# A change to a kernel

A Trainium2 kernel in Tile. Each change is traced through the code before it is run; then its result is given, and at the end why.

## The inputs

From the reference program:

~~~python
D_MODEL = 1024
BATCH = 1
SEQ = 1024
DEPTH = 2
CHUNK = 64
D_MIX = D_MODEL
EPS = 1e-6
LRU_WIDTH = 3 * D_MIX // 8
LRU_HEAD_DIM = 64
LRU_HEADS = LRU_WIDTH // LRU_HEAD_DIM
CONV_WIDTH = 4
LRU_C = 8.0
MLA_HEADS = 6
MLA_NOPE = 64
MLA_ROPE = 32
MLA_V = 64
MLA_WIDTH = MLA_HEADS * MLA_V
Q_RANK = 192
KV_RANK = 128
ROPE_THETA = 10000.0
Q_BLOCK = 128
SGU_WIDTH = D_MIX - LRU_WIDTH - MLA_WIDTH
SGU_GROUPS = 4
SGU_GROUP_DIM = SGU_WIDTH // SGU_GROUPS
SGU_BLOCK = 128
IN_SPLITS = (LRU_WIDTH, LRU_WIDTH,
             Q_RANK, KV_RANK, MLA_ROPE, MLA_WIDTH,
             SGU_WIDTH, SGU_WIDTH, SGU_WIDTH)
D_IN = sum(IN_SPLITS)
kernel_name = "hybrid_rglru_mla_sgu_sandwich"
_drawn_inputs = setup_inputs
def setup_inputs(seed: int = 0) -> dict:
    key = jax.random.key(seed)
    ks = jax.random.split(key, 24)
    f32 = jnp.float32
    def nrm(k, shape, scale):
        return jax.random.normal(k, shape, f32) * scale
    def gain(k, shape):
        return 1.0 + 0.05 * jax.random.normal(k, shape, f32)
    x = jax.random.normal(ks[0], (BATCH, SEQ, D_MODEL), f32)
    offset = jax.random.randint(ks[1], (BATCH, 1), 0, 4096, dtype=jnp.int32)
    positions = (offset + jnp.arange(SEQ, dtype=jnp.int32)[None, :]).astype(jnp.int32)
    a0 = jax.random.uniform(ks[2], (DEPTH, LRU_WIDTH), f32, minval=0.9, maxval=0.999)
    s0 = a0 ** (1.0 / LRU_C)
    lru_lambda = jnp.log(s0) - jnp.log1p(-s0)
    return {
        "x": x,
        "positions": positions,
        "pre_norm_g": gain(ks[3], (DEPTH, D_MODEL)),
        "w_in": nrm(ks[4], (DEPTH, D_MODEL, D_IN), D_MODEL ** -0.5),
        "conv_w": nrm(ks[5], (DEPTH, CONV_WIDTH, LRU_WIDTH), CONV_WIDTH ** -0.5),
        "conv_b": nrm(ks[6], (DEPTH, LRU_WIDTH), 0.02),
        "lru_wa": nrm(ks[7], (DEPTH, LRU_HEADS, LRU_HEAD_DIM, LRU_HEAD_DIM), LRU_HEAD_DIM ** -0.5),
        "lru_ba": nrm(ks[8], (DEPTH, LRU_WIDTH), 0.1),
        "lru_wx": nrm(ks[9], (DEPTH, LRU_HEADS, LRU_HEAD_DIM, LRU_HEAD_DIM), LRU_HEAD_DIM ** -0.5),
        "lru_bx": nrm(ks[10], (DEPTH, LRU_WIDTH), 0.1),
        "lru_lambda": lru_lambda,
        "q_norm_g": gain(ks[11], (DEPTH, Q_RANK)),
        "w_uq": nrm(ks[12], (DEPTH, Q_RANK, MLA_HEADS * (MLA_NOPE + MLA_ROPE)), Q_RANK ** -0.5),
        "kv_norm_g": gain(ks[13], (DEPTH, KV_RANK)),
        "w_ukv": nrm(ks[14], (DEPTH, KV_RANK, MLA_HEADS * (MLA_NOPE + MLA_V)), KV_RANK ** -0.5),
        "sgu_norm_g": gain(ks[15], (DEPTH, SGU_WIDTH)),
        "sgu_norm_b": nrm(ks[16], (DEPTH, SGU_WIDTH), 0.02),
        "sgu_w": nrm(ks[17], (DEPTH, SGU_GROUPS, SGU_BLOCK, SGU_BLOCK), SGU_BLOCK ** -0.5),
        "sgu_b": gain(ks[18], (DEPTH, SGU_GROUPS, SGU_BLOCK)),
        "branch_norm_g": gain(ks[19], (DEPTH, D_MIX)),
        "w_out": nrm(ks[20], (DEPTH, D_MIX, D_MODEL), D_MIX ** -0.5),
        "post_norm_g": gain(ks[21], (DEPTH, D_MODEL)),
    }
def setup_inputs(seed=0):
    import zlib
    import numpy as np
    out = dict(_drawn_inputs(seed))
    spreads = {}
    factors = {'lru_ba': 3.51, 'sgu_norm_g': 3.577, 'sgu_norm_b': 8.0, 'sgu_b': 3.199}
    for name, (base, spread) in spreads.items():
        noise = np.random.default_rng([zlib.crc32(name.encode()), seed]).standard_normal(out[name].shape)
        drawn = base * np.exp(spread * noise) if base else spread * noise
        out[name] = __import__('jax').numpy.asarray(drawn.astype(out[name].dtype))
    for name, factor in factors.items():
        out[name] = (out[name] * factor).astype(out[name].dtype)
    return out
~~~

## The kernel

This version passes the check below. Parts that the changes do not touch are left out, as marked.

~~~python
import numpy as np
import concourse.bass as bass
import concourse.tile as tile
from concourse import mybir
from concourse.masks import make_identity
F32 = mybir.dt.float32
F32R = mybir.dt.float32r
BF16 = mybir.dt.bfloat16
I32 = mybir.dt.int32
AF = mybir.ActivationFunctionType
ALU = mybir.AluOpType
AX = mybir.AxisListType
T = 1024
D = 1024
NT = T // 128
DEPTH = 2
EPS = 1e-6
HEADS = 6
SCALE = float(np.float32(96.0) ** np.float32(-0.5))
C_XA, C_GA, C_LAT, C_GB, C_U, C_V, C_GC = 0, 384, 768, 1120, 1504, 1760, 2016
W_ROWS = (0, 128, 256, 768, 896, 384, 512, 640)
YA, YC, YB = 0, 3, 5
RSQ = -1.0 / 8192
TWO_PI = 2.0 * np.pi
EXP_C = (1.0, 0.5, 1.0 / 6, 1.0 / 24, 1.0 / 120, 1.0 / 720, 1.0 / 5040)
def _cut(value, lowest_bit):
    q = 2.0 ** lowest_bit
    return float(np.floor(value / q) * q)
NR, NF, NH = 33, 7, 3
W_ON_V = (C_U, C_GC)
Q_ON_V = ((0, 0), (0, 1), (1, 1), (4, 0))
Y_ON_V = (2, 4, 5, 6, 8, 9, 13, 14, 16, 19, 20, 21, 23)
WO_ON_V = (1, 4, 5)
EARLY = (20, 22)
class Slots:
    def __init__(self, pool, count, width, dt, name):
        self.free_list = [pool.tile([128, width], dt, name=f"{name}{i}") for i in range(count)]
        self.owner, self.retired = {}, []
    def take(self, shape):
        t = self.free_list.pop(0)
        if len(t.shape) == len(shape) == 3:
            self.owner[id(t)] = (t, t)
            return t
        n = 1
        for d in shape[1:]:
            n *= d
        v = t[:, 0:n]
        if len(shape) == 3:
            v = v.rearrange("p (a b) -> p a b", b=shape[2])
        elif len(shape) == 4:
            v = v.rearrange("p (a b c) -> p a b c", b=shape[2], c=shape[3])
        self.owner[id(v)] = (v, t)
        return v
    def give(self, v):
        t = self.owner.pop(id(v))[1]
        if not any(t is r for r in self.retired):
            self.free_list.append(t)
    def lend(self, t):
        self.retired = [r for r in self.retired if r is not t]
        self.free_list.append(t)
    def retire(self, t):
        self.retired.append(t)
        self.free_list = [r for r in self.free_list if r is not t]
    def idle(self, t):
        return not any(t is o for _, o in self.owner.values())
def trunk_kernel(tc, A, out):
    nc = tc.nc
    keep = tc.keep_in_program_order
    V, S_, G, PE = nc.vector, nc.scalar, nc.gpsimd, nc.tensor
    cst = tc.alloc_tile_pool(name="cst", bufs=1)
    dram = tc.alloc_tile_pool(name="dram", bufs=1, space=bass.MemoryType.DRAM)
    pps = tc.alloc_tile_pool(name="pps", bufs=1, space=bass.MemoryType.PSUM)
    banks = {"P2": [pps.tile([128, 1024], F32, name=f"pw{i}") for i in range(2)],
             "P1": [pps.tile([128, 512], F32, name=f"pa{i}") for i in range(4)]}
    banks["PF"] = [p[:, c:c + 512] for c in (0, 512) for p in banks["P2"]] + banks["P1"][2:]
    banks["PG"] = banks["P1"][0:2]
    banks["PT"] = banks["P1"][0:3]
    banks["PO"] = [banks["P1"][3][:, 0:256], banks["P1"][3][:, 256:512]]
    banks["PL"] = [banks["P2"][0][:, c:c + 512] for c in (0, 512)]
    banks["PM"] = [banks["P2"][1][:, c:c + 512] for c in (0, 512)]
    banks["PH"] = [p[:, c:c + 512] for c in (0, 512) for p in banks["P2"]]
    banks["PU"] = banks["P1"][2:]
    banks["P8"] = banks["PH"] + banks["P1"]
    banks["P0"] = banks["P1"] + banks["PH"]
    banks["PK"] = banks["PG"] + banks["PM"]
    turn = dict.fromkeys(banks, -1)
    def bank(kind):
        turn[kind] = (turn[kind] + 1) % len(banks[kind])
        return banks[kind][turn[kind]]
    ring = cst.tile([128, 48, 8], F32, name="ring")
    ring_at = [0]
    def SM(n):
        ring_at[0] = (ring_at[0] + 1) % 48
        return ring[:, ring_at[0], 0:n]
    def mm3(ps, sh, sl, mh, ml, start, stop):
        PE.matmul(ps, lhsT=sh, rhs=mh, start=start, stop=False)
        PE.matmul(ps, lhsT=sh, rhs=ml, start=False, stop=False)
        PE.matmul(ps, lhsT=sl, rhs=mh, start=False, stop=stop)
    def rsqrt(ms, n, out=None):
        x, y, u = SM(n), SM(n), SM(n)
        V.tensor_scalar(out=x, in0=ms, scalar1=EPS, scalar2=None, op0=ALU.add)
        V.tensor_scalar(out=y.bitcast(I32), in0=x.bitcast(I32), scalar1=-0.5,
                        scalar2=float(0x5F3759DF), op0=ALU.mult, op1=ALU.add)
        for c in (3.0, 12.0, 768.0):
            if n == 1:
                V.scalar_tensor_tensor(out=u, in0=y, scalar=x, in1=y, op0=ALU.mult, op1=ALU.mult)
            else:
                V.tensor_tensor(out=u, in0=y, in1=y, op=ALU.mult)
                V.tensor_tensor(out=u, in0=u, in1=x, op=ALU.mult)
            V.scalar_tensor_tensor(out=y, in0=u, scalar=c, in1=y, op0=ALU.subtract, op1=ALU.mult)
        if out is not None:
            V.tensor_scalar(out=out, in0=y, scalar1=RSQ, scalar2=None, op0=ALU.mult)
        return y
    ident = cst.tile([128, 128], F32, name="ident")
    make_identity(nc, ident)
    ones = cst.tile([128, 1], F32, name="ones")
    V.memset(ones, 1.0)
    Y = cst.tile([128, 8, T], F32, name="Y")
    MQ = cst.tile([128, T], F32, name="MQ")
    par = cst.tile([128, 80], F32, name="par")
    hb = cst.tile([128, 12], F32, name="hb")
    k2 = cst.tile([128, 6], F32, name="k2")
    m2k2 = cst.tile([128, 6], F32, name="m2k2")
    CK = cst.tile([128, NT, 16], F32, name="CK")
    SK = cst.tile([128, NT, 16], F32, name="SK")
    pg = cst.tile([128, DEPTH * 8], F32, name="pg")
    bst = cst.tile([128, NT, 6], F32, name="bst")
    mv = cst.tile([128, NT, 2], F32, name="mv")
    msa, msb, msc, ra, rc, rb = [cst.tile([128, NT], F32, name=s) for s in ("msa", "msb", "msc", "ra", "rc", "rb")]
    tails = cst.tile([128, 3, 4], F32, name="tails")
    rt = cst.tile([128, 2, 64], F32, name="rt")
    RS = Slots(cst, NR, 1024, F32R, "R")
    FS = Slots(cst, NF, 1024, F32, "F")
    HS = Slots(cst, NH, 512, F32, "H")
    YS = Slots(cst, 0, 1024, F32, "Y")
    yrow = [Y[:, r] for r in range(8)]
    yhalf = [Y[:, 2 * i:2 * i + 2, 0:512] for i in range(4)]
    x1_dram = dram.tile([T, D], F32, name="x1")
    def load_x(src, t):
        x = FS.take((128, 2, 512))
        nc.sync.dma_start(out=x, in_=src[t * 128:(t + 1) * 128, :].rearrange("p (a b) -> p a b", b=512))
        return x
    def load_bcast(src):
        g = FS.take((128, 2, 512))
        nc.sync.dma_start(out=g.rearrange("p a b -> p (a b)"), in_=src.partition_broadcast(128))
        V.tensor_scalar(out=g, in0=g, scalar1=RSQ, scalar2=None, op0=ALU.mult)
        return g
    def load_pre_gain():
        st = HS.take((128, 128))
        V.memset(st, 0.0)
        nc.sync.dma_start(out=st[0:DEPTH * 8, :], in_=A["pre_norm_g"].rearrange("l (k p) -> (l k) p", p=128))
        pp = bank("P1")
        PE.transpose(pp[:, 0:128], st, ident)
        V.tensor_copy(pg, pp[:, 0:DEPTH * 8])
        HS.give(st)
    def load_params():
        prow = HS.take((128, 128))
        V.memset(prow, 0.0)
        for r, n, src in (
            (0, 24, A["conv_w"].rearrange("l t (f p) -> (l t f) p", p=128)),
            (24, 6, A["conv_b"].rearrange("l (f p) -> (l f) p", p=128)),
            (30, 6, A["lru_ba"].rearrange("l (f p) -> (l f) p", p=128)),
            (36, 6, A["lru_bx"].rearrange("l (f p) -> (l f) p", p=128)),
            (42, 6, A["lru_lambda"].rearrange("l (f p) -> (l f) p", p=128)),
            (48, 16, A["branch_norm_g"].rearrange("l (f p) -> (l f) p", p=128)),
            (64, 8, A["sgu_b"].rearrange("l g p -> (l g) p")),
            (72, 2, A["q_norm_g"][:, 0:128]),
            (74, 2, A["kv_norm_g"]),
        ):
            nc.sync.dma_start(out=prow[r:r + n, :], in_=src)
        for d in (0, 64):
            nc.sync.dma_start(out=prow[76:78, d:d + 64], in_=A["q_norm_g"][:, 128:192])
        return prow
    def turn_params(prow):
        pp = bank("P1")
        keep(PE.transpose(pp[:, 0:128], prow, ident))
        keep(V.tensor_copy(par, pp[:, 0:80]))
        HS.give(prow)
    def softplus_consts():
        V.tensor_scalar(out=hb, in0=par[:, 30:42], scalar1=0.5, scalar2=None, op0=ALU.mult)
        lam = par[:, 42:48]
        n = 6
        ab, kf, r, p, e, z, w = [SM(n) for _ in range(7)]
        V.tensor_scalar(out=ab, in0=lam, scalar1=-1.0, scalar2=None, op0=ALU.mult)
        V.tensor_tensor(out=ab, in0=ab, in1=lam, op=ALU.min)
        V.tensor_scalar(out=ab, in0=ab, scalar1=-80.0, scalar2=None, op0=ALU.max)
        V.tensor_scalar(out=kf, in0=ab, scalar1=float(1 / np.log(2)), scalar2=None, op0=ALU.mult)
        V.tensor_scalar(out=kf, in0=kf, scalar1=12582912.0, scalar2=None, op0=ALU.add)
        V.tensor_scalar(out=kf, in0=kf, scalar1=-12582912.0, scalar2=None, op0=ALU.add)
        ln2h = _cut(np.log(2), -14)
        V.scalar_tensor_tensor(out=r, in0=kf, scalar=-ln2h, in1=ab, op0=ALU.mult, op1=ALU.add)
        V.scalar_tensor_tensor(out=r, in0=kf, scalar=-float(np.log(2) - ln2h), in1=r, op0=ALU.mult, op1=ALU.add)
        V.tensor_scalar(out=p, in0=r, scalar1=EXP_C[-1], scalar2=None, op0=ALU.mult)
        for c in EXP_C[-2::-1]:
            V.scalar_tensor_tensor(out=p, in0=p, scalar=c, in1=r, op0=ALU.add, op1=ALU.mult)
        V.tensor_scalar(out=p, in0=p, scalar1=1.0, scalar2=None, op0=ALU.add)
        V.tensor_scalar(out=kf, in0=kf, scalar1=127.0, scalar2=None, op0=ALU.add)
        V.tensor_scalar(out=e.bitcast(I32), in0=kf, scalar1=8388608.0, scalar2=None, op0=ALU.mult)
        V.tensor_tensor(out=e, in0=e, in1=p, op=ALU.mult)
        V.tensor_scalar(out=z, in0=e, scalar1=2.0, scalar2=None, op0=ALU.add)
        V.reciprocal(out=z, in_=z)
        V.tensor_tensor(out=z, in0=z, in1=e, op=ALU.mult)
        V.tensor_tensor(out=w, in0=z, in1=z, op=ALU.mult)
        V.tensor_scalar(out=p, in0=w, scalar1=1.0 / 17, scalar2=None, op0=ALU.mult)
        for c in (15, 13, 11, 9, 7, 5, 3):
            V.scalar_tensor_tensor(out=p, in0=p, scalar=1.0 / c, in1=w, op0=ALU.add, op1=ALU.mult)
        V.scalar_tensor_tensor(out=p, in0=p, scalar=1.0, in1=z, op0=ALU.add, op1=ALU.mult)
        V.tensor_scalar(out=k2, in0=lam, scalar1=-1.0, scalar2=0.0, op0=ALU.mult, op1=ALU.max)
        V.scalar_tensor_tensor(out=k2, in0=p, scalar=2.0, in1=k2, op0=ALU.mult, op1=ALU.add)
        V.tensor_scalar(out=k2, in0=k2, scalar1=2.0, scalar2=None, op0=ALU.mult)
        V.tensor_scalar(out=m2k2, in0=k2, scalar1=-2.0, scalar2=None, op0=ALU.mult)
    def rope_tables():
        pos_i = cst.tile([128, NT], I32, name="pos_i")
        nc.sync.dma_start(out=pos_i, in_=A["positions"].rearrange("b (t p) -> p (b t)", p=128),
                          allow_slow_non_contiguous=True)
        frow = cst.tile([128, 16], F32, name="frow")
        nc.sync.dma_start(out=frow, in_=A["inv_freq"].partition_broadcast(128))
        pos = SM(NT)
        keep(V.tensor_copy(pos, pos_i))
        W = FS.take((128, 8, NT * 16))
        ang, q1, q2, t2, r, s2 = [W[:, i].rearrange("p (t f) -> p t f", f=16) for i in range(6)]
        V.tensor_tensor(out=ang, in0=pos.unsqueeze(2).to_broadcast([128, NT, 16]),
                        in1=frow.unsqueeze(1).to_broadcast([128, NT, 16]), op=ALU.mult)
        big, one = TWO_PI * 512, TWO_PI
        c1 = _cut(big, -1)
        c2 = _cut(big - c1, -14)
        c3 = float(big - c1 - c2)
        d1 = _cut(one, -10)
        d2 = _cut(one - d1, -23)
        d3 = float(one - d1 - d2)
        def nearest(dst, src, k):
            V.tensor_scalar(out=dst, in0=src, scalar1=float(k), scalar2=None, op0=ALU.mult)
            V.tensor_scalar(out=dst, in0=dst, scalar1=12582912.0, scalar2=None, op0=ALU.add)
            V.tensor_scalar(out=dst, in0=dst, scalar1=-12582912.0, scalar2=None, op0=ALU.add)
        def axpy(dst, q, c, src):
            V.scalar_tensor_tensor(out=dst, in0=q, scalar=-c, in1=src, op0=ALU.mult, op1=ALU.add)
        nearest(q1, ang, 1 / big)
        axpy(ang, q1, c1, ang)
        V.tensor_scalar(out=t2, in0=q1, scalar1=-c2, scalar2=None, op0=ALU.mult)
        V.tensor_tensor(out=r, in0=ang, in1=t2, op=ALU.add)
        nearest(q2, r, 1 / one)
        axpy(r, q2, d1, ang)
        V.tensor_tensor(out=r, in0=r, in1=t2, op=ALU.add)
        axpy(r, q2, d2, r)
        axpy(r, q1, c3, r)
        axpy(r, q2, d3, r)
        V.tensor_scalar(out=r, in0=r, scalar1=3.1415925, scalar2=-3.1415925, op0=ALU.min, op1=ALU.max)
        S_.activation(SK, r, AF.Sin)
        S_.activation(s2, r, AF.Sin, scale=0.5)
        V.tensor_tensor(out=s2, in0=s2, in1=s2, op=ALU.mult)
        V.tensor_scalar(out=CK, in0=s2, scalar1=-2.0, scalar2=1.0, op0=ALU.mult, op1=ALU.add)
        FS.give(W)
        TQ = FS.take((128, NT, 128))
        V.memset(TQ[:, :, 0:64], SCALE)
        for o, tab, c in ((64, CK, SCALE), (80, CK, SCALE), (96, SK, -SCALE), (112, SK, SCALE)):
            V.tensor_scalar(out=TQ[:, :, o:o + 16], in0=tab, scalar1=c, scalar2=None, op0=ALU.mult)
        for h in range(2):
            ps = bank("PL")
            for t in range(4):
                PE.transpose(ps[:, t * 128:(t + 1) * 128], TQ[:, h * 4 + t, :], ident)
            V.tensor_copy(MQ[:, h * 512:(h + 1) * 512], ps)
        FS.give(TQ)
# ... lines 263 to 275 left out
    def prenorm(xs, ns, order=lambda i: i, eng=None):
        r = row_rsqrt(xs, order=order)
        for i, (x, n) in enumerate(zip(xs, ns)):
            (eng or V).tensor_scalar(out=n, in0=x, scalar1=r[:, i:i + 1], scalar2=RSQ, op0=ALU.mult, op1=ALU.mult)
        return ns
    def turn_pair(l, xn, hT, pair, slots):
        half, o = pair // 2, (pair % 2) * 256
        for kk in range(4):
            ps = bank("P1")
            pv = ps.rearrange("p (k t) -> p k t", k=2)
            for j in range(2):
                for i in range(2):
                    PE.transpose(pv[:, j, i * 128:(i + 1) * 128],
                                 xn[i][:, kk // 2, (2 * (kk % 2) + j) * 128:(2 * (kk % 2) + j + 1) * 128], ident)
            h, lo = hT[half][kk]
# ... lines 291 to 298 left out
    def new_hT():
        return [(RS.take((128, 2, 512)), RS.take((128, 2, 512))) for _ in range(4)]
    def split(src, h, lo, eng=None):
        S_.activation(h, src, AF.Copy)
        (eng or G).tensor_tensor(out=lo, in0=src, in1=h.bitcast(F32), op=ALU.subtract)
    class W:
        def __init__(self, l, c0, n, per, now=True):
            self.n, self.per, self.parts, self.staged, self.eng = n, per, [], [], V if c0 in W_ON_V else G
            for q in range(8 // per):
                st = FS.take((128, per, n))
                nc.sync.dma_start(out=st, in_=A["w_in"][l, q * per * 128:(q + 1) * per * 128, c0:c0 + n]
                                  .rearrange("(k p) c -> p k c", p=128))
                self.staged.append(st)
                if now:
                    self.split()
        def split(self, order=lambda i: i):
            for st in self.staged:
                h, lo = RS.take((128, self.per, self.n)), RS.take((128, self.per, self.n))
                order(S_.activation(h, st, AF.Copy))
                self.eng.tensor_tensor(out=lo, in0=st, in1=h.bitcast(F32), op=ALU.subtract)
                FS.give(st)
                self.parts.append((h, lo))
            self.staged = []
        def __call__(self, k):
            h, lo = self.parts[k // self.per]
            return h[:, k % self.per], lo[:, k % self.per]
        def give(self):
            for p in self.parts:
                for t in p:
                    RS.give(t)
    def feat(ps, hT, w, m, half, ts=slice(0, 512)):
        for k in range(8):
            wh, wl = w(k)
            hh, hl = hT[half][k // 2]
            mm3(ps[:, ts], wh[:, m * 128:(m + 1) * 128], wl[:, m * 128:(m + 1) * 128], hh[:, k % 2, ts],
                hl[:, k % 2, ts], k == 0, k == 7)
    def toks(hT, w, t, n, kind="P1"):
        ps = bank(kind)
        for k in range(8):
            wh, wl = w(k)
            hh, hl = hT[t // 4][k // 2]
            o = (t % 4) * 128
            mm3(ps[:, 0:n], hh[:, k % 2, o:o + 128], hl[:, k % 2, o:o + 128], wh, wl, k == 0, k == 7)
        return ps
    def gate_in(ps, yf, half):
        th = HS.take((128, 512))
        S_.activation(th, ps, AF.Tanh, scale=0.5)
        yv = Y[:, yf, half * 512:(half + 1) * 512]
        V.scalar_tensor_tensor(out=yv, in0=th, scalar=1.0, in1=ps, op0=ALU.add, op1=ALU.mult)
        HS.give(th)
    def load_gates(l):
        st = FS.take((128, 2, 3, 128))
        V.memset(st, 0.0)
        for g, name in enumerate(("lru_wa", "lru_wx")):
            for hh in range(2):
                nc.sync.dma_start(out=st[hh * 64:(hh + 1) * 64, g, :, hh * 64:(hh + 1) * 64],
                                  in_=A[name][l].rearrange("(f e) i j -> e i f j", e=2)[hh])
        h, lo = RS.take((128, 2, 3, 128)), RS.take((128, 2, 3, 128))
        keep(S_.activation(h, st, AF.Copy))
        keep(V.tensor_tensor(out=lo, in0=st, in1=h.bitcast(F32), op=ALU.subtract))
        FS.give(st)
        return h, lo
    def conv(l, f, half, ps, xc):
        c0 = half * 512
        def w(j):
            return par[:, l * 12 + j * 3 + f:l * 12 + j * 3 + f + 1]
        S_.activation(xc[:, c0:c0 + 512], ps, AF.Identity, scale=w(3), bias=par[:, 24 + l * 3 + f:25 + l * 3 + f])
        if half == 0:
            V.tensor_copy(tails[:, f, 0:3], ps[:, 509:512])
        for s in (1, 2, 3):
            o = xc[:, c0 + s:c0 + 512]
            V.scalar_tensor_tensor(out=o, in0=ps[:, 0:512 - s], scalar=w(3 - s), in1=o, op0=ALU.mult, op1=ALU.add)
            if half == 1:
# ... lines 372 to 374 left out
    def lru_steps(l, f, xc, gw):
        c = l * 3 + f
        st = {}
        def parts():
            st["h"], st["l"] = RS.take((128, 1024)), RS.take((128, 1024))
            split(xc, st["h"], st["l"], V)
        def gates(half):
            hs = slice(half * 512, (half + 1) * 512)
            for g in range(2):
                if half == 0:
                    st["t%d" % g] = FS.take((128, 1024))
                ps = bank("PG")
                mm3(ps, gw[0][:, g, f], gw[1][:, g, f], st["h"][:, hs], st["l"][:, hs], True, True)
                S_.activation(st["t%d" % g][:, hs], ps, AF.Tanh, scale=0.5, bias=hb[:, g * 6 + c:g * 6 + c + 1])
            if half == 1:
                RS.give(st["h"])
                RS.give(st["l"])
        def e1():
            st["v"], st["a"] = FS.take((128, 1024)), FS.take((128, 1024))
            S_.activation(st["v"], st["t0"], AF.Tanh, scale=k2[:, c:c + 1], bias=k2[:, c:c + 1])
            S_.activation(st["a"], st["t0"], AF.Exp, scale=m2k2[:, c:c + 1], bias=m2k2[:, c:c + 1])
        def e2():
            a, v, e = st["a"], st["v"], st["t0"]
            V.tensor_scalar(out=a, in0=a, scalar1=1.0, scalar2=None, op0=ALU.add)
            V.scalar_tensor_tensor(out=e, in0=v, scalar=1.0, in1=a, op0=ALU.add, op1=ALU.mult)
        def e3():
            a, v, e = st["a"], st["v"], st["t0"]
            V.scalar_tensor_tensor(out=e, in0=e, scalar=4.0, in1=a, op0=ALU.subtract, op1=ALU.mult)
            V.tensor_scalar(out=a, in0=e, scalar1=-0.5, scalar2=-1.0, op0=ALU.mult, op1=ALU.add)
            S_.activation(v, v, AF.Sqrt)
        def e4():
            e, v, gx = st["t0"], st["v"], st["t1"]
            V.tensor_tensor(out=e, in0=e, in1=v, op=ALU.mult)
            V.scalar_tensor_tensor(out=gx, in0=gx, scalar=1.0, in1=xc, op0=ALU.add, op1=ALU.mult)
            FS.give(v)
            FS.give(xc)
        def e5():
            e, gx = st["t0"], st["t1"]
            V.scalar_tensor_tensor(out=e, in0=e, scalar=-0.25, in1=gx, op0=ALU.mult, op1=ALU.mult)
            V.tensor_tensor_scan(out=gx, data0=st["a"], data1=e, initial=0.0, op0=ALU.mult, op1=ALU.add)
            FS.give(e)
            FS.give(st["a"])
        def e6():
            V.scalar_tensor_tensor(out=Y[:, YA + f, :], in0=st["t1"], scalar=0.5, in1=Y[:, YA + f, :],
                                   op0=ALU.mult, op1=ALU.mult)
            FS.give(st["t1"])
        return [parts, lambda: gates(0), lambda: gates(1), e1, e2, e3, e4, e5, e6]
    pend = []
    def drain(n=1):
        for _ in range(n):
            if pend:
                pend.pop(0)()
    def stats(f0, n, ms, t0, width, eng, kind):
        sq = []
        for j in range(n):
            q = HS.take((128, 512))
            S_.activation(q, Y[:, f0 + j, t0:t0 + 512], AF.Square)
            sq.append(q)
            if j:
                eng.tensor_tensor(out=sq[0], in0=sq[0], in1=q, op=ALU.add)
                HS.give(q)
        ps = bank(kind)
        for i in range(4):
            PE.matmul(ps[:, i:i + 1], lhsT=sq[0][:, i * 128:(i + 1) * 128], rhs=ones,
                      start=True, stop=True)
        HS.give(sq[0])
        V.tensor_scalar(out=ms, in0=ps[:, 0:4],
                        scalar1=1.0 / width, scalar2=None, op0=ALU.mult)
    for r in yrow:
        FS.lend(r)
    load_pre_gain()
    xn = [load_x(A["x"][0], t) for t in range(2)]
    ws = {0: W(0, 0, 256, 4)}
    xn += [load_x(A["x"][0], t) for t in range(2, 4)]
    hT = [new_hT()]
    x4 = [load_x(A["x"][0], t) for t in range(4, NT)]
    ws[1] = W(0, 256, 256, 4, now=False)
    prow = load_params()
    prenorm(xn[:2], xn[:2])
    turn_pair(0, xn[:2], hT, 0, FS)
    prenorm(xn[2:], xn[2:])
    for p in range(2):
        prenorm(x4[2 * p:2 * p + 2], x4[2 * p:2 * p + 2], keep, G)
    turn_pair(0, xn[2:], hT, 1, FS)
    ws[1].split(keep)
    turn_params(prow)
    xn, xs = x4, FS
    for l in range(DEPTH):
        xc, last, gw = {}, [], []
        def group(g, half):
            pss = [bank("PF") for m in range(2)]
            if g == 0:
                for p in range(2):
                    for m in range(2):
                        feat(pss[m], hT, ws[g], m, half, slice(p * 256, (p + 1) * 256))
            for m in range(2):
                f = 2 * g + m
                ps = pss[m]
                if g:
                    feat(ps, hT, ws[g], m, half)
                if f < 3:
                    if half == 0:
                        xc[f] = FS.take((128, 1024))
                    conv(l, f, half, ps, xc[f])
                    if half == 1:
                        steps = lru_steps(l, f, xc[f], gw)
                        pend.extend(steps[:-1])
                        last.append(steps[-1])
                else:
                    gate_in(ps, YA + f - 3, half)
                drain(3)
            if half == 1:
                ws[g].give()
        group(0, 0)
        hT.append(new_hT())
        for p in range(2):
            turn_pair(l, xn[2 * p:2 * p + 2], hT, 2 + p, xs)
        if l:
            for r in yrow[3:]:
                FS.lend(r)
        else:
            for r in yrow[:3]:
                FS.retire(r)
        if l:
            ws[1] = W(l, 256, 256, 4)
        gw.extend(load_gates(l))
        ws[2] = W(l, 512, 256, 4, now=False)
        ws[2].split(*([keep] if l == 0 else []))
        group(1, 0)
        if l == 0:
            softplus_consts()
        group(0, 1)
        group(1, 1)
        w = W(l, C_U, 512, 2)
        group(2, 0)
        group(2, 1)
        pend.extend(last)
        pend.append(lambda: [RS.give(t) for t in gw])
        for r in yrow[3:5]:
            FS.retire(r)
        vg, ug, gg = [], [], []
        def bgain(j):
            return par[:, 48 + l * 8 + j:49 + l * 8 + j]
        sg = HS.take((128, 2, 256))
        nc.sync.dma_start(out=sg[:, 0], in_=A["sgu_norm_g"][l].partition_broadcast(128))
        nc.sync.dma_start(out=sg[:, 1], in_=A["sgu_norm_b"][l].partition_broadcast(128))
        vparts = {}
        def sgu_norm(half):
            r = rsqrt(mv[:, half * 4:half * 4 + 4, 1], 4)
            for i in range(4):
                t = half * 4 + i
                V.tensor_scalar(out=vg[half][:, i], in0=vg[half][:, i], scalar1=mv[:, t, 0:1], scalar2=r[:, i:i + 1],
                                op0=ALU.subtract, op1=ALU.mult)
        def sgu_affine(half):
            V.scalar_tensor_tensor(out=vg[half], in0=vg[half], scalar=RSQ, in1=sg[:, 0:1].to_broadcast([128, 4, 256]),
                                   op0=ALU.mult, op1=ALU.mult)
            V.tensor_tensor(out=vg[half], in0=vg[half], in1=sg[:, 1:2].to_broadcast([128, 4, 256]), op=ALU.add)
            vparts[half] = RS.take((128, 4, 256)), RS.take((128, 4, 256))
            split(vg[half], *vparts[half], G)
            FS.give(vg[half])
        def sgu_mix(half):
            h, lo = vparts[half]
            for g in range(4):
                cs = slice(g * 64, (g + 1) * 64)
                ps = bank("PG")[:, 0:256]
                mm3(ps, swh[:, g * 128:(g + 1) * 128], swl[:, g * 128:(g + 1) * 128], h[:, :, cs], lo[:, :, cs],
                    True, True)
                uv = ug[half][:, :, cs]
                V.scalar_tensor_tensor(out=uv, in0=ps.rearrange("p (n c) -> p n c", c=64),
                                       scalar=par[:, 64 + l * 4 + g:65 + l * 4 + g], in1=uv,
                                       op0=ALU.add, op1=ALU.mult)
            RS.give(h)
            RS.give(lo)
        wgc = W(l, C_GC, 256, 4)
        for t in range(NT):
            if t % 4 == 0:
                vg.append(FS.take((128, 4, 256)))
                ug.append(FS.take((128, 4, 256)))
            ps = toks(hT, w, t, 512, "P8")
            v = vg[t // 4][:, t % 4]
            S_.activation(v, ps[:, 256:512], AF.Gelu_apprx_tanh)
            V.bn_stats(out=bst[:, t], in_=v)
            V.bn_aggr(out=mv[:, t], in_=bst[:, t])
            S_.activation(ug[t // 4][:, t % 4], ps[:, 0:256], AF.Gelu_apprx_tanh)
            if t == 3:
                pend.extend([lambda: sgu_norm(0), lambda: sgu_affine(0)])
            drain(2)
        w.give()
        drain(100)
        sw = HS.take((128, 4, 128))
        nc.sync.dma_start(out=sw, in_=A["sgu_w"][l].rearrange("g i j -> i g j"))
        V.memset(sw[0:64, :, 64:128], 0.0)
        swp = bank("PH")
        for g in range(4):
            PE.transpose(swp[:, g * 128:(g + 1) * 128], sw[:, g], ident)
        HS.give(sw)
        swt = RS.take((128, 2, 512))
        swh, swl = swt[:, 0], swt[:, 1]
        split(swp[:, 0:512], swh, swl, V)
        if l == 0:
            rope_tables()
        pend.extend([lambda: sgu_norm(1), lambda: sgu_affine(1), lambda: sgu_mix(0), lambda: sgu_mix(1)])
        w, wl = wgc, W(l, C_LAT, 352, 2)
        for t in range(NT):
            if t % 4 == 0:
                gg.append(FS.take((128, 4, 256)))
            ps = toks(hT, w, t, 256, "PK")
            th = HS.take((128, 256))
            S_.activation(th, ps[:, 0:256], AF.Tanh, scale=0.5)
# ... lines 584 to 591 left out
        def sgu_gate(half):
            V.scalar_tensor_tensor(out=ug[half], in0=ug[half], scalar=0.5, in1=gg[half], op0=ALU.mult, op1=ALU.mult)
            for i in range(4):
                S_.activation(gg[half][:, i], ug[half][:, i], AF.Square, scale=1.0 / 16,
                              accum_out=msc[:, half * 4 + i:half * 4 + i + 1])
            FS.give(gg[half])
        def ratios():
            rsqrt(msa, NT, ra)
            rsqrt(msc, NT, rc)
            q = SM(NT)
            V.scalar_tensor_tensor(out=q, in0=msa, scalar=EPS, in1=ra, op0=ALU.add, op1=ALU.mult)
            V.tensor_tensor(out=rc, in0=q, in1=rc, op=ALU.mult)
        def gain_a():
            for j in range(3):
                V.tensor_scalar(out=Y[:, YA + j], in0=Y[:, YA + j], scalar1=bgain(j), scalar2=None, op0=ALU.mult)
        def sgu_out(half):
            assert all(FS.idle(r) for r in yrow[3:5])
            for i in range(4):
                t = half * 4 + i
                V.tensor_scalar(out=ug[half][:, i], in0=ug[half][:, i], scalar1=rc[:, t:t + 1], scalar2=None,
                                op0=ALU.mult)
            for j in range(2):
                ps = bank("PM")[:, 0:512]
                for i in range(4):
                    PE.transpose(ps[:, i * 128:(i + 1) * 128], ug[half][:, i, j * 128:(j + 1) * 128], ident)
                S_.activation(Y[:, YC + j, half * 512:(half + 1) * 512], ps, AF.Copy, scale=bgain(6 + j))
            FS.give(ug[half])
# ... lines 619 to 630 left out
        for t in range(NT):
# ... lines 632 to 651 left out
            if t % 4 == 3:
                half = t // 4
                hs = slice(half * 512, (half + 1) * 512)
                for b in range(3):
                    tp = bank("PG")[:, 0:512]
                    for i in range(4):
                        PE.transpose(tp[:, i * 128:(i + 1) * 128],
                                     latn[2 * half + i // 2][:, i % 2, b * 128:(b + 1) * 128], ident)
                    if b == 1:
# ... lines 661 to 673 left out
        def load_uq(r0, n, gcol):
            st = FS.take((128, 6, 128))
            for d in range(0, 128, n):
                nc.sync.dma_start(out=st[d:d + n, :, 0:96],
                                  in_=A["w_uq"][l, r0:r0 + n, :].rearrange("r (h c) -> r h c", c=96))
            g = par[:, gcol:gcol + 1]
            for o, i, c in ((96, 80, 16), (112, 64, 16), (0, 0, 96)):
                V.tensor_scalar(out=st[:, :, o:o + c], in0=st[:, :, i:i + c], scalar1=g, scalar2=RSQ, op0=ALU.mult,
# ... lines 682 to 694 left out
        nc.sync.dma_start(out=st, in_=A["w_ukv"][l])
        V.tensor_scalar(out=st, in0=st, scalar1=par[:, 74 + l:75 + l], scalar2=RSQ, op0=ALU.mult, op1=ALU.mult)
        ukh, ukl = RS.take((128, 2, 6, 64)), RS.take((128, 2, 6, 64))
        sv = st.rearrange("p (h s c) -> p s h c", s=2, c=64)
        for s in range(2):
            split(sv[:, s], ukh[:, s], ukl[:, s], V)
        FS.give(st)
        vs, vt, qs, kbs = {}, [], {}, {0: kb}
        def values(t):
            ps = bank("P1")
            ts = slice(t * 128, (t + 1) * 128)
            mm3(ps[:, 0:384], kvh[:, ts], kvl[:, ts], ukh[:, 1].rearrange("p h c -> p (h c)"),
                ukl[:, 1].rearrange("p h c -> p (h c)"), True, True)
            if t % 2 == 0:
                vs["a", t // 2] = RS.take((128, 2, 4, 128))
            if t % 4 == 0:
                vs["b", t // 4] = RS.take((128, 4, 2, 128))
            va, vb = vs["a", t // 2], vs["b", t // 4]
            v = [va[:, t % 2, h] for h in range(4)] + [vb[:, t % 4, h] for h in range(2)]
            pv = ps[:, 0:384].rearrange("p (h c) -> p h c", c=64)
            for d, h0, h1 in ((va[:, t % 2], 0, 4), (vb[:, t % 4], 4, 6)):
                S_.activation(d[:, :, 0:64], pv[:, h0:h1], AF.Copy)
                V.tensor_tensor(out=d[:, :, 64:128], in0=pv[:, h0:h1], in1=d[:, :, 0:64].bitcast(F32), op=ALU.subtract)
            vt.append(v)
        def more_keys(p):
            kb = kbs.setdefault(p, [])
            while len(kb) < 2:
                kb.append((RS.take((128, 1024)), RS.take((128, 1024))))
                for i in range(2):
                    S_.activation(kb[-1][i][64:128], kb0[i][64:128].bitcast(F32), AF.Copy)
        def keys(p):
            kb = kbs[p % 2]
            for half in range(2):
                hs = slice(half * 512, (half + 1) * 512)
                ps = bank("P1" if p == 0 else "PT")
                wh = ukh[:, 0, 2 * p:2 * p + 2].rearrange("p h c -> p (h c)")
                wl = ukl[:, 0, 2 * p:2 * p + 2].rearrange("p h c -> p (h c)")
                mm3(ps, wh, wl, kvh[:, hs], kvl[:, hs], True, True)
                for e in range(2):
                    src = ps[e * 64:(e + 1) * 64]
                    kh, kl = kb[e]
                    S_.activation(kh[0:64, hs], src, AF.Copy)
                    V.tensor_tensor(out=kl[0:64, hs], in0=src, in1=kh[0:64, hs].bitcast(F32), op=ALU.subtract)
            if p == 2:
                for t in (ukh, ukl, kvh, kvl):
                    RS.give(t)
        def drop_keys(p):
            for e in kbs[p]:
                for t in e:
                    RS.give(t)
        def queries(h, half):
            hs = slice(half * 512, (half + 1) * 512)
            ps = bank("PU" if not vt else "PT")
            mm3(ps, uq[0][h], uq[1][h], qh0[:, hs], ql0[:, hs], True, False)
            PE.matmul(ps, lhsT=uq[2][h], rhs=q1[:, hs], start=False, stop=False)
            PE.matmul(ps, lhsT=uq[3][h], rhs=q1[:, hs], start=False, stop=True)
            qm = HS.take((128, 512))
            V.tensor_tensor(out=qm, in0=ps, in1=MQ[:, hs], op=ALU.mult)
            q = RS.take((128, 2, 512))
            split(qm, q[:, 0], q[:, 1], V if (h, half) in Q_ON_V else G)
            HS.give(qm)
            qs[h, half] = q
            if (h, half) == (HEADS - 1, 1):
                for t in (*uqs, qh0, ql0, q1):
                    RS.give(t)
        probs = {}
        def scores(h, j):
            kh, kl = kbs[h // 2 % 2][h % 2]
            q = qs[h, j // 2]
            if j < 2:
                pair = FS.take((128, 2, 512))
                pw = bank("P2")
            else:
                pair = None
            res = []
            for i in (2 * j, 2 * j + 1):
                n = (i + 1) * 128
                o = (i % 4) * 128
                sh, sl = q[:, 0, o:o + 128], q[:, 1, o:o + 128]
                ps = bank("P2") if j >= 2 else pw[:, (i % 2) * 512:(i % 2 + 1) * 512]
                step = n // 2 if n == 640 else 512
                for c0 in range(0, n, step):
                    w = max(256, min(step, n - c0))
                    o0 = c0 // step * 512
                    mm3(ps[:, o0:o0 + w], sh, sl, kh[:, c0:c0 + w], kl[:, c0:c0 + w], True, True)
                    if c0 <= i * 128 < c0 + step:
                        d0 = o0 + i * 128 - c0 + 64
                        V.memset(ps[0:64, d0:d0 + 64], -1e30)
                if step < 512:
                    sv = ps.rearrange("p (a b) -> p a b", b=512)[:, :, 0:step]
                else:
                    sv = ps[:, 0:n].rearrange("p (a b) -> p a b", a=1)
                mx, sm, rs = SM(1), SM(1), SM(1)
                V.tensor_reduce(out=mx, in_=sv, axis=AX.XY, op=ALU.max, negate=True)
                p = FS.take((128, 1024)) if j >= 2 else pair[:, i % 2]
                S_.activation(p[:, 0:n].rearrange("p (a b) -> p a b", a=sv.shape[1]), sv, AF.Exp, bias=mx, accum_out=sm)
                V.reciprocal(out=rs, in_=sm)
                G.tensor_scalar(out=p[:, 0:n], in0=p[:, 0:n], scalar1=rs, scalar2=1.0, op0=ALU.mult, op1=ALU.mult)
                res.append(p)
            probs[h, j] = res, [pair] if j < 2 else res
            if j % 2 == 1:
                RS.give(q)
            if j == 3 and h in (3, 5):
                drop_keys(h // 2 % 2)
        def mixv(h, j):
            p, held = probs.pop((h, j))
            nb = 2 * j + 2
            o = bank("PO")
            for b0 in range(0, nb, 2):
                ps = bank("PT")
                pv = ps.rearrange("p (b q) -> p b q", b=2)
                end = b0 == nb - 2
                for c, b in ((0, b0 + 1), (1, b0)):
                    for i in range(2):
                        if not (end and c == 0 and i == 0):
                            PE.transpose(pv[:, c, i * 128:(i + 1) * 128], p[i][:, b * 128:(b + 1) * 128], ident)
                pt = RS.take((128, 2, 512))
                c0 = 128 if end else 0
                if end:
                    G.memset(pt[:, :, 0:128].bitcast(F32), 0.0)
                split(ps[:, c0:512], pt[:, 0, c0:512], pt[:, 1, c0:512], V)
                for c, b in ((1, b0), (0, b0 + 1)):
                    sv = vt[b][h]
                    for part in range(2):
                        PE.matmul(o, lhsT=sv, rhs=pt[:, part, c * 256:(c + 1) * 256],
                                  start=(b == 0 and part == 0), stop=(b == nb - 1 and part == 1))
                RS.give(pt)
            for t in held:
                FS.give(t)
            r0 = (h % 2) * 64
            mine, other = slice(r0, r0 + 64), slice(64 - r0, 128 - r0)
            tmp = HS.take((128, 256))
            S_.activation(tmp[mine], o[other], AF.Copy, scale=0.5)
            V.scalar_tensor_tensor(out=tmp[mine], in0=o[mine], scalar=0.5, in1=tmp[mine],
                                   op0=ALU.mult, op1=ALU.add)
            yv = Y[mine, YB + h // 2, j * 256:(j + 1) * 256]
            (V if units.index((h, j)) in Y_ON_V else G).tensor_tensor(out=yv, in0=yv, in1=tmp[mine], op=ALU.mult)
            HS.give(tmp)
        wo = []
        def tile_cols(t):
            return ((0, 512), (512, 768), (768, 1024)) if t == NT - 1 else ((0, 1024),)
        def project(t, a, b, bufs=None):
            ts = slice(t * 128, (t + 1) * 128)
            yh, yl, z = bufs or (RS.take((128, 8, 128)), RS.take((128, 8, 128)), FS.take((128, 2, 512)))
            split(Y[:, a:b, ts], yh[:, a:b], yl[:, a:b], G)
            ps = bank("P2")
            zf = z.rearrange("p a b -> p (a b)")
            for c0, c1 in tile_cols(t):
                c = slice(c0, c1)
                for k in range(a, b):
                    for d in range(c0, c1, 512):
                        cs = slice(d, min(d + 512, c1))
                        mm3(ps[:, cs], yh[:, k], yl[:, k], wo[k][0][:, cs], wo[k][1][:, cs], k == a, k == b - 1)
                if a == 0:
                    S_.activation(zf[:, c], ps[:, c], AF.Copy, scale=ra[:, t:t + 1])
                else:
                    V.scalar_tensor_tensor(out=zf[:, c], in0=ps[:, c], scalar=rb[:, t:t + 1], in1=zf[:, c],
                                           op0=ALU.mult, op1=ALU.add)
            return yh, yl, z
        def load_wo():
            k = len(wo)
            r = W_ROWS[k]
            st = FS.take((128, 1024))
            nc.sync.dma_start(out=st, in_=A["w_out"][l, r:r + 128, :])
            h, lo = RS.take((128, 1024)), RS.take((128, 1024))
# ... lines 860 to 872 left out
        def prepare(n):
            if n < len(units):
                h, j = units[n]
                if j == 0 and h % 2 == 0:
                    keys(h // 2)
                if j % 2 == 0:
                    queries(h, j // 2)
# ... lines 880 to 912 left out
        for n in range(len(units)):
# ... lines 914 to 916 left out
            mixv(*units[n])
            if n >= len(units) - 4 and n % 2:
                half = units[n][1] // 2
                hv = slice(half * 4, half * 4 + 4)
                stats(YB, 3, msb[:, hv], half * 512, 384, V, "P0")
                rsqrt(msb[:, hv], 4, rb[:, hv])
            while len(wo) < 8 and n >= 8 and len(RS.free_list) >= 7 and len(FS.free_list) >= 3:
                load_wo()
            if n in EARLY and len(wo) >= 5:
                started[EARLY.index(n)] = project(EARLY.index(n), 0, 5)
        for v in vs.values():
# ... lines 928 to 975 left out
        FS.give(gpost)
    for p in (pps, dram, cst):
        p.release()
def kernel(x, positions, pre_norm_g, w_in, conv_w, conv_b, lru_wa, lru_ba, lru_wx, lru_bx, lru_lambda, q_norm_g, w_uq,
# ... lines 980 to 982 left out
    arrays = dict(locals())
    arrays = {k: np.ascontiguousarray(v) for k, v in arrays.items() if not k.startswith("_")}
    arrays["inv_freq"] = (10000.0 ** (-np.arange(16) / 16.0)).astype(np.float32)
    nc = _bacc.Bacc("TRN2", target_bir_lowering=False, num_devices=1)
    A = {k: nc.dram_tensor(f"in_{k}", v.shape, mybir.dt.from_np(v.dtype), kind="ExternalInput").ap()
         for k, v in arrays.items()}
    out = nc.dram_tensor("out_y", arrays["x"].shape, F32, kind="ExternalOutput").ap()
    with tile.TileContext(nc, schedule_with_timeline_sim=True) as tc:
        trunk_kernel(tc, A, out)
    res = _run(nc, [{f"in_{k}": v for k, v in arrays.items()}], core_ids=[0])
    return res.results[0]["out_y"]
~~~

## The check

Each version is built for the chip and then run in the instruction-level simulator with its race detector on. The run must end, and the outputs must be finite and agree with the reference within bounds. A version can fail by a data race, a semaphore race, a deadlock, NaN or inf, wrong values, a read of memory that it has not written, or a refusal by the build. The simulator fills memory that was never written with NaN and refuses most reads of bytes that still belong to an earlier tile. Tile gives a tile its slot at its first write; tiles of one tag take their slots in the order in which the code first writes them, while other ready work may be reordered; a deadlock over slots is found when the kernel is built. The race detector takes semaphore waits and drains, with what follows from them, as order. Queue order serves between TensorE's matmuls and transposes, except in the row-tile case below; on another engine it does not order a compute instruction's write after an earlier compute instruction's read, whatever the distance. It also counts as data races, when nothing orders them, two engines on one PSUM bank and 32-partition quadrant, reads included; two matmuls from different row tiles of one tiling mode into one bank and quadrant; and two Pool instructions in which different Q7 cores both read or both write the same 16 partitions, the cores being counted from each operand's start partition. A wait on an engine's compute instruction covers its earlier compute instructions. Most reads of SBUF or PSUM bytes last written under another tensor's name are refused, padding included.

## Change 1, to the kernel above

~~~diff
--- before.py
+++ after.py
@@ -115,6 +115,11 @@
     make_identity(nc, ident)
     ones = cst.tile([128, 1], F32, name="ones")
     V.memset(ones, 1.0)
+    mask_a = cst.tile([1, 128], BF16, name="mask_a")
+    mask_b = cst.tile([1, 64], BF16, name="mask_b")
+    V.memset(mask_a, 0.0)
+    V.memset(mask_a[:, 0:64], 1.0)
+    V.memset(mask_b, -1e30)
     Y = cst.tile([128, 8, T], F32, name="Y")
     MQ = cst.tile([128, T], F32, name="MQ")
     par = cst.tile([128, 80], F32, name="par")
@@ -501,9 +506,9 @@
         ws[2] = W(l, 512, 256, 4, now=False)
         ws[2].split(*([keep] if l == 0 else []))
         group(1, 0)
+        group(0, 1)
         if l == 0:
             softplus_consts()
-        group(0, 1)
         group(1, 1)
         w = W(l, C_U, 512, 2)
         group(2, 0)
@@ -775,11 +780,12 @@
                 step = n // 2 if n == 640 else 512
                 for c0 in range(0, n, step):
                     w = max(256, min(step, n - c0))
+                    diag = c0 <= i * 128 < c0 + step
                     o0 = c0 // step * 512
-                    mm3(ps[:, o0:o0 + w], sh, sl, kh[:, c0:c0 + w], kl[:, c0:c0 + w], True, True)
-                    if c0 <= i * 128 < c0 + step:
+                    mm3(ps[:, o0:o0 + w], sh, sl, kh[:, c0:c0 + w], kl[:, c0:c0 + w], True, not diag)
+                    if diag:
                         d0 = o0 + i * 128 - c0 + 64
-                        V.memset(ps[0:64, d0:d0 + 64], -1e30)
+                        PE.matmul(ps[:, d0:d0 + 64], lhsT=mask_a, rhs=mask_b, start=False, stop=True)
                 if step < 512:
                     sv = ps.rearrange("p (a b) -> p a b", b=512)[:, :, 0:step]
                 else:
~~~

### Trace

1. The diff, hunk by hunk.
   - Hunk 1 adds `mask_a` ([1,128] BF16) and `mask_b` ([1,64] BF16) in `cst`, with three VectorE memsets.
   - Hunk 2 moves `softplus_consts()` for l = 0 from before `group(0, 1)` to after it. It touches the writes of `hb`, `k2`, `m2k2` and some `SM` ring entries.
   - Hunk 3, in `scores`, opens the accumulation group on the diagonal chunk (`stop` = `not diag`). It also replaces the VectorE memset of `ps[0:64, d0:d0+64]` by a K=1 matmul into all 128 partitions of 64 columns in the P2 banks.

2. Hunk 1, space and contents. The two tiles hold 256 and 128 bytes per partition, a small growth. `mask_a` is written whole with 0.0 and then columns 0:64 with 1.0. `mask_b` is written whole. All precede the first `scores`, under the same names. -1e30 is finite in bf16, since the exponent range is that of fp32. This hunk supplies every byte its readers need.

3. Hunk 3, arithmetic. `mask_a.T @ mask_b` gives -1e30 on output partitions 0 to 63 and a zero on 64 to 127. Added to a finite score, it gives about -1e30 where the memset formerly wrote that value. After the max is subtracted, Exp gives 0. The values agree.

4. Hunk 3, columns.
   - i = 0: n = 128, w = 256, o0 = 0, d0 = 64, columns 64 to 127, inside 0 to 255.
   - i = 4: n = 640, step = 320. The diagonal 512 falls in c0 = 320, so o0 = 512, d0 = 512+512-320+64 = 768, columns 768 to 831, inside 512 to 831.
   - i = 7: c0 = 512, d0 = 960, columns 960 to 1023, the end of the second bank.
   Each 64-column write lies within one bank and inside columns the preceding mm3 wrote. The Trainium skill's PSUM page says a matmul without `first_mm` adds where the bit is set, and mm3 has just set those bits.

5. Does the narrower `stop=True` leave the other columns unfinished? The same page says `last_mm` acts as a plain accumulate, so the hardware data are complete. Ordering before the `tensor_reduce` comes from the dependency on `ps`. Both matmuls sit on TensorE and start at partition 0, so both lie in the first row position, and MATMULs finish in program order. BF16 operands are legal, and the output is fp32 PSUM. Nothing here yields a fault from the printed lines.

6. Hunk 2: who reads `hb`, `k2` and `m2k2`, and when? `softplus_consts` is the only printed writer: `V.tensor_scalar(out=hb, in0=par[:, 30:42], ...)` and the two closing lines for `k2` and `m2k2`. The readers are in `lru_steps`: `gates` uses `bias=hb[:, g * 6 + c:...]`, and `e1` uses `k2[:, c:c + 1]` and `m2k2[:, c:c + 1]`.

7. The trips for l = 0.
   - `group(0, 0)`: half = 0, so `pend.extend` is skipped and `drain(3)` finds nothing.
   - `group(1, 0)`: half = 0, again empty.
   - `group(0, 1)`, m = 0: f = 0, half = 1, `pend.extend(steps[:-1])` queues eight steps. `drain(3)` runs `parts`, `gates(0)` and `gates(1)` at once, tracing ACTIVATEs that read `hb[:, 0:1]` and `hb[:, 6:7]`.
   - `group(0, 1)`, m = 1: f = 1 queues eight more. `drain(3)` pops `e1`, `e2`, `e3` of f = 0, so `e1` reads `k2[:, 0:1]` and `m2k2[:, 0:1]`.
   Only after that does the new order trace `softplus_consts()`.

8. Could scheduling rescue this? Tile derives dependencies from traced accesses. With the read traced first, the later write is a write after a read, so the writer is held behind the reader and not the reverse. `hb` is allocated once with bufs=1 and has no earlier write, so at the read it holds nothing. In the earlier order the write stood in front of `group(0, 1)`, with `par` already filled by `turn_params`. The moved call itself still has its inputs; only its consumers have been passed.

9. Layer 1 is no concern: the constants cover both layers in six columns. `SM` ring entries are temporaries local to the call, and the `pend` steps in between take none from the ring.

10. Weighing. The read of `hb` before any write is met first and on every schedule, followed by `k2` and `m2k2`. NaN in the gates would be its consequence if the read were let through, but the read of unwritten memory comes earlier. The mask matmul computes the right values. The forecast is a refused read of never-written memory, in `gates(0)` of f = 0.

Verdict before the run: it reads memory that it has not written, or goes out of bounds (chance of passing: 3 in 100).

### Result

The version read memory that it had not written, or went out of bounds.

~~~text
RuntimeError: Attempt to read data for sbuf tensor hb_85 (id: 14) accessed memory that's uninitialized
~~~

## Trying a fix

Steps 7 and 8 found this fault: the message's `hb_85` is the tile `hb`, read uninitialized by `gates(0)` once `group(0, 1)` precedes `softplus_consts()`. Calling it before that group restores all three constants; the mask matmul stays.

~~~diff
--- before.py
+++ after.py
@@ -507,7 +507,7 @@
         ws[2].split(*([keep] if l == 0 else []))
         group(1, 0)
-        group(0, 1)
         if l == 0:
             softplus_consts()
+        group(0, 1)
         group(1, 1)
         w = W(l, C_U, 512, 2)
~~~

The writes of `hb`, `k2` and `m2k2` again stand before the first drained steps, so every read has a writer ahead of it, in the order that passed before. No tile or byte is added. What the first fault may have hidden is the mask matmul: its `stop=True` covers only 64 columns of the opened group, and it has K=1 beside K=128. Its columns and values hold by steps 3 and 4, so a pass is likely. Chance of passing: 84 in 100.

The patched version passed the check.

The run confirms that the restored order closes the `hb` read and that the mask matmul, with its 64-column `stop=True`, passes beside it; the patched version was not run on a chip. The patch cures the fault by taking back hunk 2 whole, so the later place of `softplus_consts()` is given up. Hunks 1 and 3 remain. No run put the `k2` and `m2k2` reads to the test by themselves.

## Why change 1 failed

The deciding rule, the refusal of a read of memory never written, is stated in the check and in the message. Before the change, the call ahead of `group(0, 1)` protected these reads. A chip would be harmed: by the code, layer 0's gates for f = 0 would take whatever bytes lay in the constant's tile as bias.

The trace in hindsight. The forecast was right. Step 7 decided it by running `drain(3)` by hand, and step 8 closed the escape through scheduling.

Step 9 is right that the `pend` steps in between take none from the ring: between the old and new place of the call they are those of `lru_steps`, whose printed code calls no `SM`. It is false where it says that the constants cover both layers in six columns: that holds for `k2` and `m2k2`, but `hb` has twelve, six for each gate. Both layers are covered all the same, so the verdict is unaffected.

Recounted, step 4's columns hold: d0 = 64, 768 and 960.

The failing run leaves `k2` and `m2k2` untested, since it stopped at the first tile. The mask matmul's lines stand unchanged in the patched version, which settles them in the simulator only.

To carry over. When a block that writes constants is moved past a call that drains a queue of deferred steps, expand the queue by hand, pop by pop, and check each constant's first reader against the new place of its write.
